# Macaron feed-forward blocks around an S5 layer and sparse attention

A Trainium2 kernel in Tile, and a series of changes to it. Each change is traced through the code, then its result is given.

The kernel runs two layers, each with two feed-forward blocks; the first has an S5 state-space mixer with a GLU between them, the second has attention. Most weights arrive as granules in `raw` tiles on the SP queue, and `split_half` divides each half into an F32R high part `whi` and a remainder `wlo`, so that `mm3` builds a near-fp32 product from three TensorE matmuls. `granules` is a lazy generator: a load and its splits enter the program when a product calls `next(gen)`. Side work such as `s5_prepare`, `s5_operands` and the steps returned by `shared_kv` is also written as generators, which `background` advances between pieces of `ffn`; drain loops exhaust the last two. Data dependencies and slot releases are tracked by the framework from the order in which the code writes and reads each tile.

## The inputs

The reference program's inputs, by name, type and shape:

~~~text
x: float32 [1, 256, 1024]
rel_bias: float32 [32, 16]
ffn1_norm: float32 [2, 1024]
ffn1_w_in: float32 [2, 1024, 5632]
ffn1_w_out: float32 [2, 2816, 1024]
mix_norm: float32 [2, 1024]
ffn2_norm: float32 [2, 1024]
ffn2_w_in: float32 [2, 1024, 5632]
ffn2_w_out: float32 [2, 2816, 1024]
s5_a_re: float32 [1, 64, 64]
s5_a_im: float32 [1, 64, 64]
s5_log_dt: float32 [1, 64]
s5_b_re: float32 [1, 64, 64, 16]
s5_b_im: float32 [1, 64, 64, 16]
s5_c_re: float32 [1, 64, 16, 64]
s5_c_im: float32 [1, 64, 16, 64]
s5_d: float32 [1, 64, 16]
s5_w_glu: float32 [1, 1024, 1024]
kv_norm: float32 [1024]
w_kv: float32 [1024, 1536]
k_norm_cmp: float32 [64]
k_norm_slc: float32 [64]
k_norm_win: float32 [64]
cmp_pos_k: float32 [32, 64]
cmp_pos_v: float32 [32, 64]
cmp_k_w1: float32 [32, 64, 128]
cmp_k_w2: float32 [128, 64]
cmp_v_w1: float32 [32, 64, 128]
cmp_v_w2: float32 [128, 64]
w_qg: float32 [1, 1024, 1072]
q_norm: float32 [1, 64]
w_o: float32 [1, 1024, 1024]
~~~

## The kernel

This version passes the check below. Parts that the changes do not touch are left out, as marked.

~~~python
import math
from contextlib import ExitStack
from itertools import chain
import concourse.bass as bass
import concourse.tile as tile
from concourse import mybir
from concourse._compat import with_exitstack
F32 = mybir.dt.float32
F32R = mybir.dt.float32r
I32 = mybir.dt.int32
AF = mybir.ActivationFunctionType
ALU = mybir.AluOpType
PSUM = bass.MemoryType.PSUM
P = 128
D = 1024
KT = D // P
FF = 2816
NCH = FF // 256
NFF = FF // P
EPS = 1e-6
TWO_PI = 6.283185
MAGIC = 12582912.0
# ... lines 23 to 26 left out
def kernel_body(ctx: ExitStack, tc: tile.TileContext, A, out, stop=None):
    nc = tc.nc
    V, S, G, T = nc.vector, nc.scalar, nc.gpsimd, nc.tensor
    pers = ctx.enter_context(tc.tile_pool(name="pers", bufs=1))
    rawp = ctx.enter_context(tc.tile_pool(name="rawp", bufs=2))
    hip = ctx.enter_context(tc.tile_pool(name="hip", bufs=3))
    lop = ctx.enter_context(tc.tile_pool(name="lop", bufs=3))
    small = ctx.enter_context(tc.tile_pool(name="small", bufs=2))
    dscr = ctx.enter_context(tc.tile_pool(name="dscr", bufs=1, space=bass.MemoryType.DRAM))
    class Banks:
        tag = "tr"
    def mm_bank():
        return Banks.mm.tile([P, 512], F32, name="mm")
    def tr_bank():
        return Banks.tr.tile([P, 512], F32, name=Banks.tag)
    h = pers.tile([P, 2, D], F32, name="h")
    ident = pers.tile([P, P], F32, name="ident")
    gains = pers.tile([P, 6, KT], F32, name="gains")
    nhalf = pers.tile([P, 8], F32, name="nhalf")
    V.memset(nhalf, -0.5)
    S.activation(small.tile([P, 8], F32, name="warm"), nhalf, AF.Silu)
    nc.sync.dma_start(out=ident, in_=A["ident"])
    nc.sync.dma_start(out=h[:, 0, :], in_=A["x"][0])
    nc.sync.dma_start(out=gains, in_=A["gains"])
    class Last:
        dma = None
    def load_granule(ap, w):
        raw = rawp.tile([P, 2048], F32, name="raw")[:, 0:4 * w]
        Last.dma = nc.sync.dma_start(out=raw, in_=ap)
        return raw
    raw0 = rawp.tile([P, 2048], F32, name="raw")
    nc.sync.dma_start(out=raw0[:, 0:1024], in_=A["w_in1_0"][0, 0][:, 0:1024])
    nc.sync.dma_start(out=h[:, 1, :], in_=A["x"][1])
    nc.sync.dma_start(out=raw0[:, 1024:2048], in_=A["w_in1_0"][0, 0][:, 1024:2048])
    def split_half(raw, j, w, gain, k0):
        hi = hip.tile([P, 1024], F32R, name="whi")[:, 0:2 * w]
        lo = lop.tile([P, 1024], F32R, name="wlo")[:, 0:2 * w]
        r = raw[:, j * 2 * w:(j + 1) * 2 * w]
        if gain is None:
            S.activation(hi, r, AF.Copy)
        for s_ in range(2):
            c = slice(s_ * w, (s_ + 1) * w)
            if gain is None:
                V.tensor_tensor(out=lo[:, c], in0=r[:, c], in1=hi[:, c].bitcast(F32), op=ALU.subtract)
            else:
                g_ = gains[:, gain, k0 + s_:k0 + s_ + 1]
                S.activation(hi[:, c], r[:, c], AF.Identity, scale=g_)
                V.scalar_tensor_tensor(out=lo[:, c], in0=r[:, c], scalar=g_, in1=hi[:, c].bitcast(F32), op0=ALU.mult, op1=ALU.subtract)
        return hi, lo
    def granules(aps, w=512, gain=None, first=None):
        for n, ap in enumerate(aps):
            raw = first if n == 0 and first is not None else load_granule(ap, w)
            for j in range(2):
                hi, lo = split_half(raw, j, w, gain, ((n % 2) * 2 + j) * 2)
                for s_ in range(2):
                    yield hi[:, s_ * w:(s_ + 1) * w], lo[:, s_ * w:(s_ + 1) * w]
    def mm3(ps, xT, k, t, w, start, stop_):
        xh, xl = (xT[:, i, k, t * P:(t + 1) * P] for i in range(2))
        wh, wl = w
        T.matmul(ps, lhsT=xh, rhs=wh, start=start, stop=False)
        T.matmul(ps, lhsT=xh, rhs=wl, start=False, stop=False)
        T.matmul(ps, lhsT=xl, rhs=wh, start=False, stop=stop_)
    def gemm(acc, xT, gen, kts=KT, lead=False):
        for k0 in range(0, kts, 4):
            ws = [next(gen) for _ in range(4)] if lead else None
            for t_ in range(2) if lead else (None,):
                for k in range(k0, k0 + 4):
                    w = ws[k - k0] if lead else next(gen)
                    for t in ((t_,) if lead else range(2)):
                        mm3(acc[t], xT, k, t, w, k == 0, k == kts - 1)
    def row_square(hc, t, hf, ss):
        junk = small.tile([P, 512], mybir.dt.bfloat16, name="junk", bufs=1)
        S.activation(junk, hc[:, t, hf * 512:(hf + 1) * 512], AF.Square, scale=1.0 / 32.0, accum_out=ss[:, 2 * t + hf:2 * t + hf + 1])
    def row_rstd(t, ss, rs):
        ms = small.tile([P, 1], F32, name="ms")
        V.scalar_tensor_tensor(out=ms, in0=ss[:, 2 * t:2 * t + 1], scalar=EPS, in1=ss[:, 2 * t + 1:2 * t + 2], op0=ALU.add, op1=ALU.add)
        G.tensor_tensor(out=rs[:, t:t + 1], in0=ms, in1=nhalf[:, 0:1], op=ALU.pow)
    def split(dst_hi, dst_lo, src):
        S.activation(dst_hi, src, AF.Copy)
        V.tensor_tensor(out=dst_lo, in0=src, in1=dst_hi.bitcast(F32), op=ALU.subtract)
    class Acts:
        def __init__(self, hc):
            self.h = hc
            self.xT = pers.tile([P, 2, KT, 256], F32R, name="xT")
            self.rs = small.tile([P, 2], F32, name="rs", bufs=4)
            self.ss = small.tile([P, 4], F32, name="ss")
        def fill(self, t, kq):
            ps = tr_bank()
            for j in range(4):
                k = kq * 4 + j
                T.transpose(ps[:, j * P:(j + 1) * P], self.h[:, t, k * P:(k + 1) * P], ident)
            hi, lo = (self.xT[:, i, kq * 4:kq * 4 + 4, t * P:(t + 1) * P] for i in range(2))
            split(hi, lo, ps.rearrange("p (j c) -> p j c", j=4))
            row_square(self.h, t, kq, self.ss)
            if kq == 1:
                row_rstd(t, self.ss, self.rs)
    def background(bg, n, si, vi):
        with ExitStack() as st:
            for i in (si, vi, Last.dma):
                if i is not None:
                    st.enter_context(tc.issue_after(i.ins))
            for _ in range(n):
                next(bg, None)
    def ffn(x, gi, w_in, w_out, res, perm=False, bg1=None, bg2=None, done=None, first=None):
        with tc.tile_pool(name="ffn", bufs=1) as fp, tc.tile_pool(name="ffn2", bufs=2) as fp2:
            gT = fp.tile([P, 2, NFF, 256], F32R, name="gT")
            xT, rs = x.xT, x.rs
            pend = []
            bg1, bg2 = bg1 or iter(()), bg2 or bg1 or iter(())
            def flush():
                while pend:
                    c, gt = pend.pop(0)
                    ps = tr_bank()
                    for f in range(2):
                        for t in range(2):
                            T.transpose(ps[:, (f * 2 + t) * P:(f * 2 + t + 1) * P], gt[:, t, f * P:(f + 1) * P], ident)
                    if perm:
                        src = ps.rearrange("p (f t c) -> p f t c", f=2, t=2)
                        hi, lo = (gT[:, i, 2 * c:2 * c + 2, :].rearrange("p f (c t) -> p f t c", t=2) for i in range(2))
                        for f in range(2):
                            split(hi[:, f], lo[:, f], src[:, f])
                    else:
                        split(gT[:, 0, 2 * c:2 * c + 2, :], gT[:, 1, 2 * c:2 * c + 2, :], ps.rearrange("p (f c) -> p f c", f=2))
            gen = granules([w_in[c, kh] for c in range(NCH) for kh in range(2)], gain=gi, first=first)
            for c in range(NCH):
                acc = [mm_bank() for _ in range(2)]
                if c == 0:
                    gemm(acc, xT, gen, lead=True)
                else:
                    for k in range(KT):
                        w = next(gen)
                        for t in range(2):
                            mm3(acc[t], xT, k, t, w, k == 0, k == KT - 1)
                        if k == 4:
                            flush()
                gt = fp2.tile([P, 2, 256], F32, name="g")
                for t in range(2):
                    sl = fp2.tile([P, 256], F32, name="sl")
                    si = S.activation(sl, acc[t][:, 0:256], AF.Silu, scale=rs[:, t:t + 1])
                    vi = V.scalar_tensor_tensor(out=gt[:, t, :], in0=acc[t][:, 256:512], scalar=rs[:, t:t + 1], in1=sl,
                                                op0=ALU.mult, op1=ALU.mult)
                pend.append((c, gt))
                background(bg1, 2, si, vi)
            gen = granules([w_out[j] for j in range(NFF // 2)])
            acc = [[mm_bank() for _ in range(2)] for _ in range(2)]
            for f in range(NFF - 2):
                for hf in range(2):
                    w = next(gen)
                    for t in range(2):
                        mm3(acc[t][hf], gT, f, t, w, f == 0, False)
                if f == 1:
                    flush()
                background(bg2, 1, None, None)
            ws = [[next(gen) for _ in range(2)] for _ in range(2)]
            for t in range(2):
                for hf in range(2):
                    for f in range(2):
                        mm3(acc[t][hf], gT, NFF - 2 + f, t, ws[f][hf], False, f == 1)
                for hf in range(2):
                    cs = slice(hf * 512, (hf + 1) * 512)
                    V.scalar_tensor_tensor(out=res[:, t, cs], in0=acc[t][hf], scalar=0.5, in1=res[:, t, cs], op0=ALU.mult, op1=ALU.add)
                    done(t, hf)
    NG = 32
    CF = 128
    def s5_prepare(sp, W):
        def nt(tag="t", w=NG):
            return sp.tile([P, w], F32, name=f"s5_{tag}", bufs=8 if tag == "t" else 1)
        def tt(o, a, b, op, eng=V):
            eng.tensor_tensor(out=o, in0=a, in1=b, op=op)
            return o
        def ts(o, a, s1, op0, s2=None, op1=None, eng=V):
            if s2 is None:
                eng.tensor_scalar(out=o, in0=a, scalar1=s1, scalar2=None, op0=op0)
            else:
                eng.tensor_scalar(out=o, in0=a, scalar1=s1, scalar2=s2, op0=op0, op1=op1)
            return o
        def stt(o, a, s1, b, op0, op1):
            V.scalar_tensor_tensor(out=o, in0=a, scalar=s1, in1=b, op0=op0, op1=op1)
            return o
        par = nt("par", 3 * NG)
        nc.sync.dma_start(out=par, in_=A["s5_par"])
        cb_ = sp.tile([P, 2, 512], F32, name="s5raw")
# ... lines 209 to 217 left out
        def exp_parts(x):
            xc = ts(nt(), x, -87.0, ALU.max, 88.0, ALU.min)
            t = ts(nt("et"), xc, LOG2E, ALU.mult, MAGIC + 127.0, ALU.add)
            n = ts(nt("en"), t, MAGIC + 127.0, ALU.subtract)
            r = stt(nt(), n, -LN2_HI, xc, ALU.mult, ALU.add)
            r = stt(nt("er"), n, -LN2_LO, r, ALU.mult, ALU.add)
            sc = nt("es")
            V.tensor_scalar(out=sc.bitcast(I32), in0=t.bitcast(I32), scalar1=23, scalar2=None, op0=ALU.logical_shift_left)
            q = ts(nt(), r, 1.0 / math.factorial(8), ALU.mult)
            for k in range(7, 0, -1):
                q = stt(nt(), q, 1.0 / math.factorial(k), r, ALU.add, ALU.mult)
            return sc, q
# ... lines 230 to 256 left out
        for j in range(8):
            gs = slice(j * 4, j * 4 + 4)
            f = sp.tile([P, 4, CF], F32, name="w1", bufs=2)
            tt(f, t2[:, gs].unsqueeze(2).to_broadcast([P, 4, CF]), cidx.unsqueeze(1).to_broadcast([P, 4, CF]), ALU.mult, eng=G)
            n = sp.tile([P, 4, CF], F32, name="w2", bufs=2)
# ... lines 262 to 264 left out
            s_ = sp.tile([P, 4, CF], F32, name="w2", bufs=2)
# ... lines 266 to 269 left out
        def b16(x, n=NG):
            return x.unsqueeze(2).to_broadcast([P, n, 16])
        def v16(x):
            return x.rearrange("p (g c) -> p g c", c=16)
        def wtile(tag, n):
            t_ = sp.tile([P, 512], F32, name=tag, bufs=2)
            return v16(t_[:, :n * 16])
# ... lines 277 to 294 left out
        bb_ = sp.tile([P, 2, 512], F32, name="s5raw")
        nc.sync.dma_start(out=bb_, in_=A["s5_b"])
        bre, bim = v16(bb_[:, 0]), v16(bb_[:, 1])
        dg = sp.tile([P, 16, 32], F32, name="dg")
# ... lines 299 to 304 left out
        for x, y, op in ((bre, bim, ALU.subtract), (bim, bre, ALU.add)):
            t1, t2_ = tt(wtile("w1", NG), x, b16(zre), ALU.mult), tt(wtile("w2", NG), y, b16(zim), ALU.mult)
            bb.append(v16(sp.tile([P, 512], F32, name=f"bb{len(bb)}")))
# ... lines 308 to 310 left out
    def s5_operands(sp, W):
        tt, v16, wtile, b16, halves, lre, lim, bb, dg, Cw, Wi = W.rest
        W.WBT = pers.tile([P, 16, 2, P], F32, name="xT")
        for qt in range(4):
            WB = sp.tile([P, 4, 2, 2, 2, 32], F32, name="WB")
            G.memset(WB, 0.0)
            gq = slice(qt * 8, qt * 8 + 8)
            def ra(x):
                return x.rearrange("p (r a) c -> p r a c", a=2)
            for ri, op in ((0, ALU.subtract), (1, ALU.add)):
                t1 = tt(wtile("w1", 8), bb[ri][:, gq], b16(lre[:, gq], 8), ALU.mult)
                t2_ = tt(wtile("w2", 8), bb[1 - ri][:, gq], b16(lim[:, gq], 8), ALU.mult)
                for rows, cc in halves:
                    tt(WB[rows, :, ri, :, 0, cc], ra(t1[rows]), ra(t2_[rows]), op)
                    G.tensor_copy(WB[rows, :, ri, :, 1, cc], ra(bb[ri][rows, gq]))
            yield
            for j in range(2):
                ps = tr_bank()
                for i in range(2):
                    for ri in range(2):
                        T.transpose(ps[:, (i * 2 + ri) * P:(i * 2 + ri + 1) * P],
                                    WB[:, 2 * j + i, ri].rearrange("p a b c -> p (a b c)"), ident)
                p0 = qt * 4 + 2 * j
                S.activation(W.WBT[:, p0:p0 + 2].rearrange("p a b c -> p (a b c)"), ps, AF.Copy)
            ps = tr_bank()
            for pr in range(4):
                for par_ in range(2):
                    for ri in range(2):
                        T.matmul(ps[64 * par_:64 * par_ + 32, pr * 32:pr * 32 + 32], lhsT=WB[:, pr, ri, par_, 1],
                                 rhs=Cw[:, 2 * (qt * 4 + pr) + par_, 1, ri], start=ri == 0, stop=ri == 1)
            for par_ in range(2):
                rows = slice(64 * par_, 64 * par_ + 32)
                tt(Wi[rows, qt * 4:qt * 4 + 4, 0, par_ * 32:par_ * 32 + 32],
                   ps[rows, 0:128].rearrange("p (r c) -> p r c", c=32), dg[rows, qt * 4:qt * 4 + 4], ALU.add)
            yield
    class S5In:
        def __init__(self, hc, rp):
            self.h = hc
            self.rs = small.tile([P, 2], F32, name="rs", bufs=4)
            self.ss = small.tile([P, 4], F32, name="ss")
            self.hn = rp.tile([P, 16, 2, 2, 32], F32, name="hn")
        def fill(self, t, hf):
            row_square(self.h, t, hf, self.ss)
            if hf == 1:
                row_rstd(t, self.ss, self.rs)
                V.tensor_scalar(out=self.hn[:, :, :, t, :], in0=self.h[:, t, :].rearrange("p (r a c) -> p r a c", a=2, c=32),
                                scalar1=self.rs[:, t:t + 1], scalar2=None, op0=ALU.mult)
    def s5(hc, x, W, rp, done):
        cosT, sinT, Cw, Wi, WBT, r2 = W.cosT, W.sinT, W.Cw, W.Wi, W.WBT, W.r2
        with tc.tile_pool(name="s5r", bufs=1) as rp, tc.tile_pool(name="s5w", bufs=2) as wp, \
                tc.tile_pool(name="ps_dr", bufs=1, space=PSUM) as pd, tc.tile_pool(name="ps_y", bufs=2, space=PSUM) as py, \
                tc.tile_pool(name="ps_g", bufs=1, space=PSUM) as pg:
            Banks.tr, Banks.tag = py, "yb"
            gmix = rp.tile([P, 16], F32, name="gmix")
            nc.sync.dma_start(out=gmix, in_=A["s5_gain"])
            uT = rp.tile([P, 16, CF], F32, name="uT")
            for q in range(4):
                ps = py.tile([P, 512], F32, name="yb")
                for j in range(4):
                    T.transpose(ps[:, j * P:(j + 1) * P], x.hn[:, q * 4 + j].rearrange("p a t c -> p (a t c)"), ident)
                V.tensor_tensor(out=uT[:, q * 4:q * 4 + 4], in0=ps.rearrange("p (j c) -> p j c", j=4),
                                in1=gmix[:, q * 4:q * 4 + 4].unsqueeze(2).to_broadcast([P, 4, CF]), op=ALU.mult)
            yT = rp.tile([P, KT, 256], F32, name="yT")
            yh = rp.tile([P, 2, KT, 256], F32R, name="yh")
            ytok = rp.tile([P, 2, D], F32, name="ytok")
            gacc = [[pg.tile([P, 512], F32, name=f"ga{t}{n}") for n in range(2)] for t in range(2)]
            gen = granules([A["w_glu"][j] for j in range(KT // 2)])
            def wt(tag):
                return wp.tile([P, 4, CF], F32, name=tag)
            def mul(tag, a, b, eng=V, view=None):
                o = wt(tag)
                eng.tensor_tensor(out=o if view is None else view(o), in0=a, in1=b, op=ALU.mult)
                return o
            def by_par(x):
                return x.rearrange("p (i a) c -> p a i c", a=2)
            def drive(cb):
                dr = pd.tile([P, 2, 2, 2, CF], F32, name="dr")
                for i in range(2):
                    for ri in range(2):
                        for a in range(2):
                            rows = slice(64 * a, 64 * a + 64)
                            T.matmul(dr[:, a, ri, i], lhsT=WBT[rows, cb * 2 + i, ri], rhs=uT[rows, cb * 2 + i], start=True, stop=True)
                gts = slice(cb * 4, cb * 4 + 4)
                co, si = by_par(cosT[:, gts]), by_par(sinT[:, gts])
                a1, a2 = mul("a1", dr[:, :, 0], co, view=by_par), mul("a2", dr[:, :, 1], si, view=by_par)
# ... lines 396 to 400 left out
            def outputs(cb, wr, wi):
                gts = slice(cb * 4, cb * 4 + 4)
                co, si = cosT[:, gts], sinT[:, gts]
                zr, zi = wt("zr"), wt("zi")
# ... lines 405 to 414 left out
                yb = py.tile([P, 512], F32, name="yb")
                for ph in range(2):
                    for i in range(2):
                        T.matmul(yb[64 * i:64 * i + 64, ph * CF:(ph + 1) * CF], lhsT=Wi[:, cb * 2 + i, ph], rhs=uT[:, cb * 2 + i],
                                 start=ph == 0, stop=False, skip_group_check=True)
                for n_, (x_, ri) in enumerate(((p1, 0), (p2, 0), (p3, 1), (p4, 1))):
                    for ph in range(2):
                        for q in range(4):
                            y = yb[32 * q:32 * q + 32]
                            if ph == 0:
                                T.matmul(y[:, 1:CF], lhsT=Cw[:, cb * 4 + q, 0, ri], rhs=x_[:, q, 0:CF - 1], start=False, stop=False,
                                         tile_position=(0, 32 * q), skip_group_check=True)
                            else:
                                T.matmul(y[:, CF:2 * CF], lhsT=Cw[:, cb * 4 + q, 1, ri], rhs=x_[:, q], start=False, stop=n_ == 3,
                                         tile_position=(0, 32 * q), skip_group_check=True)
                S.activation(yT[:, cb], yb[:, 0:256], AF.Gelu_apprx_tanh)
                split(yh[:, 0, cb], yh[:, 1, cb], yT[:, cb])
            def glu(cb):
                if cb % 4 == 3:
                    kq = cb // 4
                    for t in range(2):
                        ps = py.tile([P, 512], F32, name="yb")
                        for j in range(4):
                            T.transpose(ps[:, j * P:(j + 1) * P], yT[:, kq * 4 + j, t * P:(t + 1) * P], ident)
                        S.activation(ytok[:, t, kq * 512:(kq + 1) * 512], ps, AF.Identity, scale=0.5)
                ws = [next(gen) for _ in range(2)]
                for t in range(2):
                    for n in range(2):
                        mm3(gacc[t][n], yh, cb, t, ws[n], cb == 0, cb == KT - 1)
# ... lines 444 to 451 left out
            for t in range(2):
                for n in range(2):
                    cs = slice(n * 512, (n + 1) * 512)
                    sg = wp.tile([P, 512], F32, name="sg")
# ... lines 456 to 461 left out
    def bias_tables(kp, tp):
        rb = tp.tile([32, P], F32, name="rb")
        nc.sync.dma_start(out=rb, in_=A["rel_bias"])
        oh = tp.tile([32, 256], F32, name="oh")
# ... lines 466 to 469 left out
        rev = tp.tile([P, 384], F32, name="rev")
# ... lines 471 to 473 left out
        dr = dscr.tile([8, 16, 16, 384], F32, name="revd")
# ... lines 475 to 477 left out
        KV.B = kp.tile([P, 16, 256], F32, name="B")
# ... lines 479 to 482 left out
    def head_ss(tp, x, nh):
        rows = x.shape[0]
        sq = tp.tile([P, 384], F32, name="sq")[:rows, :nh * 64]
        G.tensor_tensor(out=sq, in0=x, in1=x, op=ALU.mult)
        ss = tp.tile([P, 8], F32, name="hss")[:rows, :nh]
        V.tensor_reduce(out=ss, in_=sq.rearrange("p (h d) -> p h d", d=64), axis=mybir.AxisListType.X, op=ALU.add)
        return ss
    def inv_sqrt(tp, ss, scale, eps):
        rows, n = ss.shape
        ms = tp.tile([P, 8], F32, name="hms")[:rows, :n]
        V.tensor_scalar(out=ms, in0=ss, scalar1=scale, scalar2=eps, op0=ALU.mult, op1=ALU.add)
        rr = tp.tile([P, 8], F32, name="hrr")[:rows, :n]
        G.tensor_tensor(out=rr, in0=ms, in1=nhalf[:rows, :n], op=ALU.pow)
        return rr
    def kv_consts(tp):
        KV.w2 = [tp.tile([P, 64], F32, name=f"cw2{i}") for i in range(2)]
        KV.kvT = [tp.tile([P, 5, 256], F32, name=f"kvT{i}") for i in range(2)]
        KV.kg = tp.tile([P, 3, 64], F32, name="kg")
        nc.sync.dma_start(out=KV.kg, in_=A["kgain"])
        for i, x in enumerate("kv"):
            nc.sync.dma_start(out=KV.w2[i], in_=A[f"cmp_{x}_w2"])
            G.memset(KV.kvT[i][:, 4, :], 0.0)
            pos = tp.tile([P, 16], F32, name=f"pos{i}")
            nc.sync.dma_start(out=pos, in_=A[f"cmp_pos_{x}"])
            G.tensor_copy(KV.kvT[i][:, 4, 0:32:2], pos)
    def shared_kv(x, kp, tp):
        KV.kT = kp.tile([P, 2, 4, 2, 256], F32R, name="kT")
        KV.V = kp.tile([P, 2, 2, 4, 64], F32, name="Vt")
        KV.kcT = kp.tile([P, 2, 4, 16], F32R, name="kcT")
        KV.Vc = kp.tile([P, 2, 4, 2, 64], F32R, name="Vc")
# ... lines 513 to 515 left out
        for n in range(3):
            acc = [mm_bank() for _ in range(2)]
            gemm(acc, x.xT, gen, lead=n == 0)
            for t in range(2):
                r = rs[:, t:t + 1]
                if n == 0:
                    kd[t] = tp.tile([P, 8, 2, 64], F32, name="kd", bufs=2)
# ... lines 523 to 525 left out
                else:
                    kt[n, t] = tp.tile([P, 256], F32, name="kt_", bufs=4)
                    S.activation(kt[n, t], acc[t][:, 0:256], AF.Identity, scale=r)
                    S.activation(KV.V[:, t, n - 1], acc[t][:, 256:512].rearrange("p (g d) -> p g d", g=4), AF.Identity, scale=r)
        def post():
            w1 = tp.tile([P, 16, P], F32, name="cw1")
# ... lines 532 to 545 left out
            for n in (1, 2):
                for t in range(2):
                    rr = inv_sqrt(tp, head_ss(tp, kt[n, t], 4), 1.0 / 64, EPS)
                    kn = tp.tile([P, 4, 64], F32, name="kn")
                    V.tensor_tensor(out=kn, in0=kt[n, t].rearrange("p (g d) -> p g d", g=4), in1=rr.unsqueeze(2).to_broadcast([P, 4, 64]), op=ALU.mult)
                    kd2 = tp.tile([P, 4, 2, 64], F32, name="kd2")
# ... lines 552 to 560 left out
            for i in range(2):
# ... lines 562 to 565 left out
                if i == 0:
                    w1 = tp.tile([P, 16, P], F32, name="cw1")
                    nc.sync.dma_start(out=w1, in_=A["cmp_v_w1"])
                hb = tp.tile([P, 1], F32, name="hb", bufs=2)
                V.tensor_copy(hb, ps[:, 60:61])
                hs = tp.tile([P, 4, 15], F32, name="hs", bufs=2)
# ... lines 572 to 574 left out
            hk = tp.tile([P, 4, 15], F32, name="hk")
            S.activation(hk, hg[0], AF.Gelu_apprx_tanh)
            hvt = tp.tile([P, 4, 4, 32], F32, name="hvt")
            G.memset(hvt, 0.0)
            S.activation(hvt[:, :, 0, 0:15], hg[1], AF.Gelu_apprx_tanh)
            for u in range(1, 4):
                G.tensor_copy(hvt[:, :, u, 0:15], hvt[:, :, 0, 0:15])
            yield
            ps2 = tr_bank()
            T.matmul(ps2[0:60, 0:64], lhsT=hk.rearrange("p g c -> p (g c)"), rhs=KV.w2[0], start=True, stop=True)
            kc = tp.tile([60, 64], F32, name="kc")
            V.tensor_copy(kc, ps2[0:60, 0:64])
            ps2 = tr_bank()
            for g in range(4):
                T.matmul(ps2[:, g * 64:(g + 1) * 64], lhsT=hvt[:, g].rearrange("p a c -> p (a c)"), rhs=KV.w2[1], start=True, stop=True)
            G.memset(KV.Vc.bitcast(F32), 0.0)
            for a in range(2):
                rows = slice(64 * a, 64 * a + 64)
                split(KV.Vc[rows, a, :, 0], KV.Vc[rows, a, :, 1], ps2[rows, 0:256].rearrange("p (g d) -> p g d", g=4))
            yield
            rr = inv_sqrt(tp, head_ss(tp, kc, 1), 1.0 / 64, EPS)
            kcd = tp.tile([60, 2, 64], F32, name="kcd")
            for u in range(2):
                V.scalar_tensor_tensor(out=kcd[:, u], in0=kc, scalar=rr, in1=KV.kg[0:60, 0], op0=ALU.mult, op1=ALU.mult)
            yield
            ps3 = tr_bank()
            T.transpose(ps3[:, 0:60], kcd.rearrange("p a d -> p (a d)"), ident[0:60, 0:60])
            G.memset(KV.kcT.bitcast(F32), 0.0)
            split(KV.kcT[:, 0, :, 0:15], KV.kcT[:, 1, :, 0:15], ps3[:, 0:60].rearrange("p (g c) -> p g c", g=4))
            yield
        return post()
    def attention(x, hc, done):
        with tc.tile_pool(name="at", bufs=1) as ap, tc.tile_pool(name="at2", bufs=2) as tp:
            qg = ap.tile([P, 64], F32, name="qg")
            nc.sync.dma_start(out=qg, in_=A["qgain"])
            vcol = ap.tile([P, 1], F32, name="vcol")
            nc.sync.dma_start(out=vcol, in_=A["valid"])
            xT, rs = x.xT, x.rs
            rsh = ap.tile([P, 2], F32, name="rsh")
            V.tensor_scalar(out=rsh, in0=rs, scalar1=0.5, scalar2=None, op0=ALU.mult)
            qT = ap.tile([P, 16, 256], F32R, name="qT")
            oT = ap.tile([P, 2, KT, 256], F32R, name="oT")
            pcT = ap.tile([P, 2, 8, P], F32R, name="pcT")
            gate = ap.tile([P, 2, 16, 3], F32, name="gate")
            pst = [ap.tile([P, 8, 2, 32], F32R, name=f"pst{i}") for i in range(2)]
            for p_ in pst:
                G.memset(p_.bitcast(F32), 0.0)
            def queries(n):
                h0, nh, wd = ((0, 4, 304), (4, 6, 384), (10, 6, 384))[n]
                acc = [mm_bank()[:, 0:wd] for _ in range(2)]
                gemm(acc, xT, granules([A[f"w_qg{n}"][kh] for kh in range(2)], wd, gain=4), lead=n == 0)
                for t in range(2):
                    qs = tp.tile([P, 384], F32, name="qs")[:, 0:nh * 64]
                    S.activation(qs, acc[t][:, 0:nh * 64], AF.Identity, scale=rs[:, t:t + 1])
                    if n == 0:
                        S.activation(gate[:, t].rearrange("p h b -> p (h b)"), acc[t][:, 256:304], AF.Tanh, scale=rsh[:, t:t + 1])
                        V.tensor_scalar(out=gate[:, t], in0=gate[:, t], scalar1=0.5, scalar2=0.5, op0=ALU.mult, op1=ALU.add)
                    sq = tp.tile([P, 384], F32, name="sq")[:, 0:nh * 64]
                    S.activation(sq, acc[t][:, 0:nh * 64], AF.Square, scale=rs[:, t:t + 1])
                    ss = tp.tile([P, 8], F32, name="hss")[:, :nh]
                    V.tensor_reduce(out=ss, in_=sq.rearrange("p (h d) -> p h d", d=64), axis=mybir.AxisListType.X, op=ALU.add)
                    rr = inv_sqrt(tp, ss, 1.0, 64 * EPS)
                    q3 = qs.rearrange("p (h d) -> p h d", d=64)
                    V.tensor_tensor(out=q3, in0=q3, in1=rr.unsqueeze(2).to_broadcast([P, nh, 64]), op=ALU.mult)
                    V.tensor_tensor(out=q3, in0=q3, in1=qg.unsqueeze(1).to_broadcast([P, nh, 64]), op=ALU.mult)
                    qst = tp.tile([P, 6, 2, 64], F32R, name="qst", bufs=1)[:, 0:nh]
                    split(qst[:, :, 0], qst[:, :, 1], q3)
                    for b0 in range(0, nh, 4):
                        nb = min(4, nh - b0)
                        ps = tr_bank()
                        for j in range(nb):
                            T.transpose(ps[:, j * P:(j + 1) * P], qst[:, b0 + j].rearrange("p a d -> p (a d)").bitcast(F32), ident)
                        S.activation(qT[:, h0 + b0:h0 + b0 + nb, t * P:(t + 1) * P], ps[:, 0:nb * P].rearrange("p (h c) -> p h c", c=P), AF.Copy)
            def compressed(h0, t):
# ... lines 649 to 654 left out
                lg = tp.tile([P, 8, 15], F32, name="clg")[:, :, 0:nv]
                k0 = 31 + (P if t == 0 else 0)
                V.tensor_tensor(out=lg, in0=ps[:, 0:P].rearrange("p (h c) -> p h c", c=16)[:, :, 0:nv],
                                in1=KV.B[:, h0:h0 + 8, k0:k0 + 16 * (nv - 1) + 1:16], op=ALU.add)
                mx = tp.tile([P, 8], F32, name="cmx")
# ... lines 660 to 662 left out
                sm = tp.tile([P, 8], F32, name="csm")
# ... lines 664 to 674 left out
            def logits(g, t):
                nk = P * (t + 1)
                Pt = tp.tile([P, 4, 2, 256], F32, name="Pt")
                mx = tp.tile([P, 8], F32, name="mx")
                sm = tp.tile([P, 8], F32, name="sm")
# ... lines 680 to 692 left out
            def mix(g, t, Pt, sm):
# ... lines 694 to 697 left out
                for br in range(2):
                    for r in range(4):
                        c = r * 2 + br
                        (G if br and r else V).tensor_scalar(out=Pt[:, r, br, 0:nk], in0=Pt[:, r, br, 0:nk], scalar1=sm[:, c:c + 1], scalar2=None, op0=ALU.mult)
                o = mm_bank()
                ov = o.rearrange("p (k a c) -> p k a c", a=2, c=P)
                for a in range(2):
                    T.matmul(ov[:, :, a], lhsT=KV.Vc[:, a, g].rearrange("p a d -> p (a d)"), rhs=pcT[:, t, 2 * g:2 * g + 2],
                             start=a == 0, stop=False, skip_group_check=True)
                for kb in range(t + 1):
                    pts = []
                    for br in range(2):
# ... lines 710 to 712 left out
                        pts.append(tp.tile([P, 512], F32, name=f"pt{br}"))
                        if br:
                            V.tensor_copy(pts[br], ps)
                        else:
                            S.activation(pts[br], ps, AF.Copy)
                    for br in range(2):
                        T.matmul(o[64 * br:64 * br + 64], lhsT=KV.V[:, kb, br, g], rhs=pts[br], start=False, stop=kb == t,
                                 tile_position=(0, 64 * br), skip_group_check=True)
                up = tp.tile([64, 512], F32, name="up")
                S.activation(up, o[64:P], AF.Copy)
                os_ = tp.tile([P, 2, P], F32, name="os_")
                uv = up.rearrange("p (k a c) -> p k a c", a=2, c=P)
                for a in range(2):
                    V.tensor_tensor(out=os_[64 * a:64 * a + 64], in0=ov[0:64, :, a], in1=uv[:, :, a], op=ALU.add)
                ts_ = slice(t * P, (t + 1) * P)
                split(oT[:, 0, 2 * g:2 * g + 2, ts_], oT[:, 1, 2 * g:2 * g + 2, ts_], os_)
            acc = []
            gen = granules([A["w_o"][j] for j in range(KT // 2)])
            def project(k0, k1):
                if not acc:
                    acc.extend([mm_bank() for _ in range(2)] for _ in range(2))
                for k in range(k0, k1, 2):
                    ws = [[next(gen) for _ in range(2)] for _ in range(2)]
                    for t in range(2):
                        for n in range(2):
                            for j in range(2):
                                mm3(acc[t][n], oT, k + j, t, ws[j][n], k + j == 0, k + j == KT - 1)
                        if k + 2 == KT:
                            for n in range(2):
                                cs = slice(n * 512, (n + 1) * 512)
                                V.tensor_tensor(out=hc[:, t, cs], in0=acc[t][n], in1=hc[:, t, cs], op=ALU.add)
                                done(t, n)
            L = {}
            def lg(g, t):
                L[g, t] = logits(g, t)
            def mx(g, t):
                mix(g, t, *L.pop((g, t)))
# ... lines 750 to 775 left out
    def dump(hc, perm):
        o = out
        if perm:
            o = out.rearrange("(c t) d -> t c d", t=2)
            for t in range(2):
                nc.sync.dma_start(out=o[t], in_=hc[:, t, :])
        else:
            for t in range(2):
                nc.sync.dma_start(out=o[t * P:(t + 1) * P, :], in_=hc[:, t, :])
    class W:
        pass
    def acts(hc):
        x = Acts(hc)
        Nxt.x = x
        return x
    class Nxt:
        x = None
    def fill_next(hc):
        def done(t, hf):
            if t == 0 and hf == 0:
                acts(hc)
            Nxt.x.fill(t, hf)
        return done
    def banks(st):
        Banks.tag = "tr"
        Banks.mm = st.enter_context(tc.tile_pool(name="ps_mm", bufs=6, space=PSUM))
        Banks.tr = st.enter_context(tc.tile_pool(name="ps_tr", bufs=2, space=PSUM))
    with tc.tile_pool(name="s5keep", bufs=1) as kp:
        W.cosT = kp.tile([P, NG, CF], F32, name="cosT")
        W.sinT = kp.tile([P, NG, CF], F32, name="sinT")
        W.Cw = kp.tile([P, NG, 2, 2, 32], F32, name="Cw")
        W.Wi = kp.tile([P, 16, 2, 64], F32, name="Wi")
        W.r2 = kp.tile([P, NG], F32, name="r2")
        x5 = S5In(h, kp)
        with ExitStack() as st:
            banks(st)
            with tc.tile_pool(name="s5pre", bufs=1) as sp:
                x = Acts(h)
                for t in range(2):
                    for hf in range(2):
                        x.fill(t, hf)
                bg2 = s5_operands(sp, W)
                ffn(x, 0, A["w_in1_0"], A["w_out1_0"], h, bg1=s5_prepare(sp, W), bg2=bg2, done=x5.fill, first=raw0)
                for _ in bg2:
                    pass
        if stop == 1:
            dump(h, True); return
        s5(h, x5, W, kp, fill_next(h))
    if stop == 2:
        dump(h, True); return
    banks(ctx)
    with ExitStack() as st:
        late = ctx.enter_context(tc.tile_pool(name="late", bufs=1))
        kvp = st.enter_context(tc.tile_pool(name="kvt", bufs=1))
        hd = dscr.tile([256, D], F32, name="hd")
        for t in range(2):
            nc.sync.dma_start(out=hd.rearrange("(c e) d -> e c d", e=2)[t], in_=h[:, t, :])
        for t in range(2):
            nc.sync.dma_start(out=h[:, t, :], in_=hd[t * P:(t + 1) * P, :])
        kv_consts(kvp)
        ffn(Nxt.x, 1, A["w_in2_0"], A["w_out2_0"], h, perm=True, bg1=bias_tables(late, kvp), done=fill_next(h))
        if stop == 3:
            dump(h, False); return
        x = Nxt.x
        bg = shared_kv(x, late, kvp)
        ffn(x, 3, A["w_in1_1"], A["w_out1_1"], h, bg1=bg, done=fill_next(h))
        for _ in bg:
            pass
    if stop == 4:
        dump(h, False); return
    attention(Nxt.x, h, fill_next(h))
    if stop == 5:
        dump(h, False); return
    def store(t, hf):
        cs = slice(hf * 512, (hf + 1) * 512)
        nc.sync.dma_start(out=out[t * P:(t + 1) * P, cs], in_=h[:, t, cs])
    ffn(Nxt.x, 5, A["w_in2_1"], A["w_out2_1"], h, done=store)
def _col(g):
    return g.reshape(8, 128).T
def _w_in(w):
    return w.reshape(2, 4, 128, 2, NCH, 256).transpose(4, 0, 2, 1, 3, 5).reshape(NCH, 2, 128, 2048)
def _w_out(w):
    return w.reshape(-1, 2, 128, 1024).transpose(0, 2, 1, 3).reshape(-1, 128, 2048)
def _sq(w):
    n = w.shape[1] // 512
    return w.reshape(2, 4, 128, n, 512).transpose(3, 0, 2, 1, 4).reshape(n, 2, 128, 2048)
def _arrays(np, I):
    A = {}
# ... lines 864 to 868 left out
    def st(a):
        return a.reshape(32, 2, 64).transpose(1, 2, 0).reshape(128, 32)
# ... lines 871 to 875 left out
    def pc(a):
        a = a.reshape(16, 2, 32).transpose(1, 2, 0)
        return np.broadcast_to(a[:, None], (2, 2, 32, 16)).reshape(128, 16)
    A["s5_d"] = pc(I["s5_d"][0])
    A["s5_gain"] = pc(I["mix_norm"][0])
    A["id4"] = np.tile(np.eye(32, dtype=np.float32), (4, 1))
    A["cidx"] = np.broadcast_to(np.arange(128, dtype=np.float32), (128, 128))
    A["w_glu"] = _w_out(I["s5_w_glu"][0])
    A["rel_bias"] = np.tile(I["rel_bias"], (1, 8))
    n = np.arange(255, -1, -1)
# ... lines 886 to 907 left out
_OUTS = [((256, 1024), 'float32')]
def kernel(**inputs):
# ... lines 910 to 916 left out
    for name, a in _arrays(_np, {k: _np.asarray(v) for k, v in inputs.items()}).items():
        arrays[f"in_{name}_dram"] = a
        args[name] = nc.dram_tensor(f"in_{name}_dram", a.shape, _mybir.dt.from_np(a.dtype), kind="ExternalInput").ap()
    outs = [nc.dram_tensor(f"out_{i}_dram", shape, _mybir.dt.from_np(_np.dtype(dtype)), kind="ExternalOutput").ap()
# ... lines 921 to 927 left out
~~~

## The check

Each version is built for the chip and then run in the instruction-level simulator with its race detector on. The run must end, and the outputs must be finite and agree with the reference within bounds. A version can fail by a data race (a PSUM bank conflict among them), a semaphore race, a deadlock, NaN or inf, wrong values, a read of memory that it has not written, or a refusal by the build. The simulator fills memory that was never written with NaN and refuses most reads of bytes that still belong to an earlier tile. Tile gives a tile its slot at its first write; tiles of one tag take their slots in the order in which the code first writes them, while other ready work may be reordered; a deadlock over slots is found when the kernel is built.

## Change 1, to the kernel above

~~~diff
--- before.py
+++ after.py
@@ -80,6 +80,25 @@
                 hi, lo = split_half(raw, j, w, gain, ((n % 2) * 2 + j) * 2)
                 for s_ in range(2):
                     yield hi[:, s_ * w:(s_ + 1) * w], lo[:, s_ * w:(s_ + 1) * w]
+    def presplit(name, aps, w=512, gain=None):
+        n = len(aps)
+        d = [dscr.tile([2 * n, P, 2 * w], F32, name=f"{name}{i}") for i in range(2)]
+        def make():
+            for i, ap in enumerate(aps):
+                raw = load_granule(ap, w)
+                for j in range(2):
+                    for dst, src in zip(d, split_half(raw, j, w, gain, ((i % 2) * 2 + j) * 2)):
+                        nc.sync.dma_start(out=dst[2 * i + j], in_=src.bitcast(F32))
+                    yield
+        return d, make()
+    def kept(d, w=512):
+        for i in range(d[0].shape[0]):
+            hi = hip.tile([P, 1024], F32R, name="whi")[:, 0:2 * w]
+            lo = lop.tile([P, 1024], F32R, name="wlo")[:, 0:2 * w]
+            nc.sync.dma_start(out=hi.bitcast(F32), in_=d[0][i])
+            nc.sync.dma_start(out=lo.bitcast(F32), in_=d[1][i])
+            for s_ in range(2):
+                yield hi[:, s_ * w:(s_ + 1) * w], lo[:, s_ * w:(s_ + 1) * w]
     def mm3(ps, xT, k, t, w, start, stop_):
         xh, xl = (xT[:, i, k, t * P:(t + 1) * P] for i in range(2))
         wh, wl = w
@@ -374,7 +393,7 @@
             yh = rp.tile([P, 2, KT, 256], F32R, name="yh")
             ytok = rp.tile([P, 2, D], F32, name="ytok")
             gacc = [[pg.tile([P, 512], F32, name=f"ga{t}{n}") for n in range(2)] for t in range(2)]
-            gen = granules([A["w_glu"][j] for j in range(KT // 2)])
+            gen = kept(W.glu)
             def wt(tag):
                 return wp.tile([P, 4, CF], F32, name=tag)
             def mul(tag, a, b, eng=V, view=None):
@@ -622,7 +641,7 @@
             def queries(n):
                 h0, nh, wd = ((0, 4, 304), (4, 6, 384), (10, 6, 384))[n]
                 acc = [mm_bank()[:, 0:wd] for _ in range(2)]
-                gemm(acc, xT, granules([A[f"w_qg{n}"][kh] for kh in range(2)], wd, gain=4), lead=n == 0)
+                gemm(acc, xT, kept(KV.wq[n], wd), lead=n == 0)
                 for t in range(2):
                     qs = tp.tile([P, 384], F32, name="qs")[:, 0:nh * 64]
                     S.activation(qs, acc[t][:, 0:nh * 64], AF.Identity, scale=rs[:, t:t + 1])
@@ -727,7 +746,7 @@
                 ts_ = slice(t * P, (t + 1) * P)
                 split(oT[:, 0, 2 * g:2 * g + 2, ts_], oT[:, 1, 2 * g:2 * g + 2, ts_], os_)
             acc = []
-            gen = granules([A["w_o"][j] for j in range(KT // 2)])
+            gen = kept(KV.wo)
             def project(k0, k1):
                 if not acc:
                     acc.extend([mm_bank() for _ in range(2)] for _ in range(2))
@@ -810,12 +829,13 @@
         with ExitStack() as st:
             banks(st)
             with tc.tile_pool(name="s5pre", bufs=1) as sp:
+                W.glu, glu = presplit("glu", [A["w_glu"][j] for j in range(KT // 2)])
                 x = Acts(h)
                 for t in range(2):
                     for hf in range(2):
                         x.fill(t, hf)
-                bg2 = s5_operands(sp, W)
-                ffn(x, 0, A["w_in1_0"], A["w_out1_0"], h, bg1=s5_prepare(sp, W), bg2=bg2, done=x5.fill, first=raw0)
+                bg2 = chain(s5_operands(sp, W), glu)
+                ffn(x, 0, A["w_in1_0"], A["w_out1_0"], h, bg1=chain(s5_prepare(sp, W), glu), bg2=bg2, done=x5.fill, first=raw0)
                 for _ in bg2:
                     pass
         if stop == 1:
@@ -837,7 +857,13 @@
         if stop == 3:
             dump(h, False); return
         x = Nxt.x
-        bg = shared_kv(x, late, kvp)
+        KV.wq, mk = [], [shared_kv(x, late, kvp)]
+        for n, wd in enumerate((304, 384, 384)):
+            d, m = presplit(f"wq{n}", [A[f"w_qg{n}"][kh] for kh in range(2)], wd, gain=4)
+            KV.wq.append(d)
+            mk.append(m)
+        KV.wo, m = presplit("wo", [A["w_o"][j] for j in range(KT // 2)])
+        bg = chain(*mk, m)
         ffn(x, 3, A["w_in1_1"], A["w_out1_1"], h, bg1=bg, done=fill_next(h))
         for _ in bg:
             pass
~~~

The change splits the weights `w_glu`, `w_qg0` to `w_qg2` and `w_o` in background steps of earlier `ffn` calls, stores both halves in `dscr` tiles, and reloads them through `kept`. Two things are to be checked: whether every block of `W.glu`, `KV.wq` and `KV.wo` is written before `kept` reads it, and whether the background's `raw`, `whi` and `wlo` tiles interleave with those of `granules` without a slot deadlock.

Each `make` step stores block `2 * i + j` of both tiles: eight blocks for `w_glu` and for `w_o`, four for each `w_qg{n}`. Both chains of the first `ffn` hold one `glu` object, so no block is made twice, and `for _ in bg2:` exhausts it before `s5` is called. `for _ in bg:` exhausts the other four generators before `attention`. `kept` reads `d[0].shape[0]` blocks, the same eight or four. Queue order does not order two DMAs, as the Trainium skill (DMA: Bandwidth & Descriptors) states; the shared `dscr` tile makes each reload wait for its store's semaphore. Every block is written first.

`granules` and `make` each load a new `raw` only after both halves of their last one are split in the code, so at most two are live in two slots. `background` is called after the matmuls on every drawn half. Foreground products hold at most four pairs, two `whi` and two `wlo` of three slots each, and `make` issues the stores of a half before it yields. Every slot wait points to earlier code, so no circle closes.

Verdict: it passes the check.

Result: the version passed the check.

## Change 2, on top of change 1

~~~diff
--- before.py
+++ after.py
@@ -834,8 +834,8 @@
                 for t in range(2):
                     for hf in range(2):
                         x.fill(t, hf)
-                bg2 = chain(s5_operands(sp, W), glu)
-                ffn(x, 0, A["w_in1_0"], A["w_out1_0"], h, bg1=chain(s5_prepare(sp, W), glu), bg2=bg2, done=x5.fill, first=raw0)
+                bg2 = s5_operands(sp, W)
+                ffn(x, 0, A["w_in1_0"], A["w_out1_0"], h, bg1=s5_prepare(sp, W), bg2=bg2, done=x5.fill, first=raw0)
                 for _ in bg2:
                     pass
         if stop == 1:
~~~

The change takes the `glu` generator out of the background work passed to the first `ffn`, leaving `s5_prepare` as `bg1` and `s5_operands` as `bg2`. Two things are to be checked: whether `s5_operands` runs to its end before `s5` reads `W.WBT` and `W.Wi`, and whether both scratch tiles in `W.glu` are fully written before `kept(W.glu)` reads them.

`s5_operands` yields twice for each of four `qt`, eight steps in all. The second half of `ffn` advances `bg2` once for each of 20 values of `f`, and `for _ in bg2:` takes whatever is left before `s5` is called. By then `W.WBT[:, p0:p0 + 2]` is written for `p0` 0, 2, up to 14, and the `tt` into `Wi` has covered all four groups. This place holds.

`W.glu, glu = presplit(...)` declares two scratch tiles of eight 128 by 1024 blocks and calls `make()`. `make` contains `yield`, so the call builds a generator and runs none of its loads, splits or stores. The diff takes that generator out of both arguments of `ffn`, and the drain loop now covers `s5_operands` alone. It is advanced zero times and stores zero of eight blocks.

`s5` still sets `gen = kept(W.glu)`. The first `next(gen)` issues `nc.sync.dma_start(out=hi.bitcast(F32), in_=d[0][i])` with `i` 0, a block nobody wrote. The simulator's fill makes all of it NaN; on a chip the weights would be missing there too.

Verdict: it produces NaN or inf.

Result: the version produced NaN or inf.

~~~text
NonfiniteError: glu0_106 has 131072 nan elements, 100%
~~~

## Change 3, on top of change 1

~~~diff
--- before.py
+++ after.py
@@ -50,14 +50,17 @@
     nc.sync.dma_start(out=gains, in_=A["gains"])
     class Last:
         dma = None
-    def load_granule(ap, w):
+    def load_granule(ap, w, pieces=False):
         raw = rawp.tile([P, 2048], F32, name="raw")[:, 0:4 * w]
-        Last.dma = nc.sync.dma_start(out=raw, in_=ap)
+        if pieces:
+            for j in range(2):
+                c = slice(j * 2 * w, (j + 1) * 2 * w)
+                nc.sync.dma_start(out=raw[:, c], in_=ap[:, c])
+                if j == 0:
+                    nc.sync.dma_start(out=h[:, 1, :], in_=A["x"][1])
+        else:
+            Last.dma = nc.sync.dma_start(out=raw, in_=ap)
         return raw
-    raw0 = rawp.tile([P, 2048], F32, name="raw")
-    nc.sync.dma_start(out=raw0[:, 0:1024], in_=A["w_in1_0"][0, 0][:, 0:1024])
-    nc.sync.dma_start(out=h[:, 1, :], in_=A["x"][1])
-    nc.sync.dma_start(out=raw0[:, 1024:2048], in_=A["w_in1_0"][0, 0][:, 1024:2048])
     def split_half(raw, j, w, gain, k0):
         hi = hip.tile([P, 1024], F32R, name="whi")[:, 0:2 * w]
         lo = lop.tile([P, 1024], F32R, name="wlo")[:, 0:2 * w]
@@ -73,9 +76,9 @@
                 S.activation(hi[:, c], r[:, c], AF.Identity, scale=g_)
                 V.scalar_tensor_tensor(out=lo[:, c], in0=r[:, c], scalar=g_, in1=hi[:, c].bitcast(F32), op0=ALU.mult, op1=ALU.subtract)
         return hi, lo
-    def granules(aps, w=512, gain=None, first=None):
+    def granules(aps, w=512, gain=None, pieces=False):
         for n, ap in enumerate(aps):
-            raw = first if n == 0 and first is not None else load_granule(ap, w)
+            raw = load_granule(ap, w, pieces and n == 0)
             for j in range(2):
                 hi, lo = split_half(raw, j, w, gain, ((n % 2) * 2 + j) * 2)
                 for s_ in range(2):
@@ -166,7 +169,7 @@
                             split(hi[:, f], lo[:, f], src[:, f])
                     else:
                         split(gT[:, 0, 2 * c:2 * c + 2, :], gT[:, 1, 2 * c:2 * c + 2, :], ps.rearrange("p (f c) -> p f c", f=2))
-            gen = granules([w_in[c, kh] for c in range(NCH) for kh in range(2)], gain=gi, first=first)
+            gen = granules([w_in[c, kh] for c in range(NCH) for kh in range(2)], gain=gi, pieces=first)
             for c in range(NCH):
                 acc = [mm_bank() for _ in range(2)]
                 if c == 0:
@@ -835,7 +838,7 @@
                     for hf in range(2):
                         x.fill(t, hf)
                 bg2 = chain(s5_operands(sp, W), glu)
-                ffn(x, 0, A["w_in1_0"], A["w_out1_0"], h, bg1=chain(s5_prepare(sp, W), glu), bg2=bg2, done=x5.fill, first=raw0)
+                ffn(x, 0, A["w_in1_0"], A["w_out1_0"], h, bg1=chain(s5_prepare(sp, W), glu), bg2=bg2, done=x5.fill, first=True)
                 for _ in bg2:
                     pass
         if stop == 1:
~~~

The change replaces the early load of `raw0` with a `pieces` mode of `load_granule`, which loads the first granule in two halves with the `h[:, 1, :]` load between them. Two things are to be checked: whether both halves of `raw` are loaded before `split_half` reads them, and whether `h[:, 1, :]` is loaded before the `x.fill` calls for `t == 1` read it.

With `pieces` true and `w` 512, `load_granule` issues DMAs into `raw[:, c]` for columns 0 to 1024 and 1024 to 2048 before it returns. `split_half` is called on the returned `raw`, so its reads of half `j` follow the write of that half in the code and wait for it. Calls without `first` pass `None`, which selects the single load. This place holds.

`h[:, 1, :]` now has its only initial load inside that same branch. `granules` is a generator, so the branch runs at the first `next(gen)`, which `gemm` makes for `c == 0` inside `ffn`. Before `ffn` is called, the loop runs `x.fill(t, hf)` four times. For `t` 1, `fill` transposes `self.h[:, t, k * P:(k + 1) * P]` and `row_square` reads `hc[:, t, ...]`. At that point only `h[:, 0, :]` has been loaded.

The reads stand earlier in the code than the load, so the load is ordered behind them and they do not wait for it. They read bytes of `h` that nothing has written yet; a chip would likewise build `xT` and `ss` for `t` 1 from leftover memory.

Verdict: it reads memory that it has not written, or goes out of bounds.

Result: the version read memory that it had not written, or went out of bounds.

~~~text
RuntimeError: Attempt to read data for sbuf tensor h_72 (id: 6) accessed memory that's uninitialized
~~~
